# A change to a kernel

A Trainium2 kernel in raw Bass. Each change is traced through the code before it is run; then its result is given, and at the end why.

## The inputs

From the reference program:

~~~python
D_MODEL = 2048
BATCH = 1
SEQ = 512
DEPTH = 1
DEC_BATCH = 1
DEC_SEQ = 64
PAST_LEN = 256
CHUNK = 64
RMS_EPS = 1e-6
ROPE_BASE = 10000.0
MIX_WIDTH = D_MODEL
RET_WIDTH = MIX_WIDTH // 2
RET_HEADS = 8
RET_DV = RET_WIDTH // RET_HEADS
RET_DK = RET_DV
MLSTM_WIDTH = MIX_WIDTH - RET_WIDTH
MLSTM_HEADS = 4
MLSTM_DV = MLSTM_WIDTH // MLSTM_HEADS
MLSTM_DK = MLSTM_DV // 2
IN_SIZES = (RET_HEADS * RET_DK, RET_HEADS * RET_DK, RET_WIDTH, RET_WIDTH,
            MLSTM_HEADS * MLSTM_DK, MLSTM_HEADS * MLSTM_DK, MLSTM_WIDTH, MLSTM_WIDTH,
            MLSTM_HEADS, MLSTM_HEADS)
IN_COLS = sum(IN_SIZES)
PEER_HEADS = 8
PEER_QDIM = 256
N_KEYS = 128
N_EXPERTS = N_KEYS * N_KEYS
PEER_TOPK = 16
EXPERT_BLOCK = 128
PLE_DIM = 256
kernel_name = 'hymba_retention_mlstm_peer_stream_step'
_drawn_inputs = setup_inputs
def setup_inputs(seed: int = 0) -> dict:
    key = jax.random.key(seed)
    ks = jax.random.split(key, 32)
    def nrm(k, shape, scale):
        return scale * jax.random.normal(k, shape, jnp.float32)
    b_gates = jnp.concatenate([
        nrm(ks[10], (DEPTH, MLSTM_HEADS), 0.1),
        jnp.linspace(3.0, 6.0, MLSTM_HEADS, dtype=jnp.float32)[None, :] + nrm(ks[11], (DEPTH, MLSTM_HEADS), 0.1)],
        axis=-1)
    return {
        'x_prompt': nrm(ks[0], (BATCH, SEQ, D_MODEL), 1.0),
        'x_sample': nrm(ks[1], (DEC_BATCH, DEC_SEQ, D_MODEL), 1.0),
        'p_prompt': nrm(ks[2], (DEPTH, BATCH, SEQ, PLE_DIM), 1.0),
        'p_sample': nrm(ks[3], (DEPTH, DEC_BATCH, DEC_SEQ, PLE_DIM), 1.0),
        'state_ret': nrm(ks[4], (DEPTH, DEC_BATCH, RET_HEADS, RET_DK, RET_DV), 1.0),
        'state_mlstm_C': nrm(ks[5], (DEPTH, DEC_BATCH, MLSTM_HEADS, MLSTM_DK, MLSTM_DV), 0.5),
        'state_mlstm_n': nrm(ks[6], (DEPTH, DEC_BATCH, MLSTM_HEADS, MLSTM_DK), 0.5),
        'state_mlstm_m': nrm(ks[7], (DEPTH, DEC_BATCH, MLSTM_HEADS), 1.0),
        'g_mix': 1.0 + nrm(ks[8], (DEPTH, D_MODEL), 0.05),
        'w_in': nrm(ks[9], (DEPTH, D_MODEL, IN_COLS), D_MODEL ** -0.5),
        'b_gates': b_gates,
        'g_ret': 1.0 + nrm(ks[12], (DEPTH, RET_WIDTH), 0.05),
        'g_mlstm': 1.0 + nrm(ks[13], (DEPTH, MLSTM_WIDTH), 0.05),
        'w_out': nrm(ks[14], (DEPTH, MIX_WIDTH, D_MODEL), MIX_WIDTH ** -0.5),
        'g_ffn': 1.0 + nrm(ks[15], (DEPTH, D_MODEL), 0.05),
        'w_peer_q': nrm(ks[16], (DEPTH, D_MODEL, PEER_HEADS * PEER_QDIM), D_MODEL ** -0.5),
        'peer_keys1': nrm(ks[17], (DEPTH, N_KEYS, PEER_QDIM // 2), (PEER_QDIM // 2) ** -0.5),
        'peer_keys2': nrm(ks[18], (DEPTH, N_KEYS, PEER_QDIM // 2), (PEER_QDIM // 2) ** -0.5),
        'peer_u': nrm(ks[19], (DEPTH, N_EXPERTS, D_MODEL), D_MODEL ** -0.5),
        'peer_v': nrm(ks[20], (DEPTH, N_EXPERTS, D_MODEL), 0.5),
        'g_ple': 1.0 + nrm(ks[21], (DEPTH, D_MODEL), 0.05),
        'w_ple_gate': nrm(ks[22], (DEPTH, D_MODEL, D_MODEL), D_MODEL ** -0.5),
        'w_ple_proj': nrm(ks[23], (DEPTH, PLE_DIM, D_MODEL), PLE_DIM ** -0.5),
        'g_final': 1.0 + nrm(ks[24], (D_MODEL,), 0.05),
    }
def setup_inputs(seed=0):
    import zlib
    import numpy as np
    out = dict(_drawn_inputs(seed))
    spreads = {}
    factors = {'g_ple': 6.676}
    for name, (base, spread) in spreads.items():
        noise = np.random.default_rng([zlib.crc32(name.encode()), seed]).standard_normal(out[name].shape)
        drawn = base * np.exp(spread * noise) if base else spread * noise
        out[name] = __import__('jax').numpy.asarray(drawn.astype(out[name].dtype))
    for name, factor in factors.items():
        out[name] = (out[name] * factor).astype(out[name].dtype)
    return out
~~~

## The kernel

This version passes the check below. Parts that the changes do not touch are left out, as marked.

~~~python
from collections import Counter, deque
from contextlib import ExitStack
import numpy as np
import concourse.bass as bass
from concourse import mybir
F32 = mybir.dt.float32
U32 = mybir.dt.uint32
ALU = mybir.AluOpType
ACT = mybir.ActivationFunctionType
AX_X = mybir.AxisListType.X
P = 128
D = 2048
KT = D // P
PROMPT, SAMPLE = 512, 64
NB = PROMPT // P + 1
SB = NB - 1
PAST = 256
EPS = 1e-6
RH, RD = 8, 128
MH, MK, MV = 4, 128, 256
RW, MW = RH * RD, MH * MV
ZC = 4 * RW + 2 * MH * MK + 2 * MW
Z_RQ, Z_RK, Z_RV = 0, RW, 2 * RW
Z_MQ = 3 * RW
Z_MK = Z_MQ + MH * MK
Z_MV = Z_MK + MH * MK
Z_RG = Z_MV + MW
Z_MO = Z_RG + RW
GROUPS = [[0], [1, 2], [3, SB]]
MAXB = 2
WQ = 4
KQ = KT // WQ
CG = 512
ZG = ZC // CG
DG = D // CG
G_RV, G_MK, G_MV, G_RG, G_MO = 6, 8, 10, 10, 12
IN_COL = [CG * i for i in range(6)] + [4 * RW + CG * i for i in range(4)] + [3 * RW, 3 * RW + CG] + [6 * RW, 6 * RW + CG]
EH, NKEY, TOPK = 8, 128, 16
HH = 2 * EH
NPICK = EH * TOPK
PAIRS = 4
PP = NPICK // PAIRS
PLE = 256
PK = PLE // P
GRP = 8
DEEP = 4
LAG = 12
ROWS = [NPICK // 2 if t == SB else NPICK for t in range(NB)]
ROW0 = [sum(ROWS[:t]) for t in range(NB)]
NROWS = sum(ROWS)
EMBEDS = [[1, 2, 3, 0], [SB]]
HALF = RD // 2
DENSE = [1, 2]
TOKENS = len(DENSE) * P
BATCH = 4
NBATCH = TOKENS // BATCH
PER = P // BATCH
VT = 4
NVG = NKEY // VT
CHUNK = 8
NCHUNK = NKEY // CHUNK
WRITE = 4
ALONE = (128, 384)
CHAIN_AT = {0: (-89, 4.0), 1: (12, 4.7), 2: (138, 8.7)}
EMBED_AT = {0: (533, 1.05), 1: (700, 1.0)}
FIRST_PICK = {1: 4.0, 2: 10.0}
LATE_PICKS = {1: [(131, 10), (148, 16), (170, 18), (200, 18), (222, 18), (246, 18), (270, 18)],
              2: [(402, 9), (424, 18), (450, 20), (472, 9), (481, 9), (490, 9), (499, 9)]}
BUILD_AT = ((352, 0.9), (390, 0.36))
DENSE_AT = (404.6, 4.0)
GROUP_ROWS = (538, 11.9)
def in_at(g, x):
    return CHAIN_AT[g][0] + 5 + CHAIN_AT[g][1] * x
def paired(what, g):
    return g > 0 and what in ("in", "out")
def done_at(g, i):
    return 2 * (i // 2) + 2 + 0.1 * (i % 2) if g else i + 1
def out_at(g, x):
    return in_at(g, ZG) + 1 + CHAIN_AT[g][1] * x
def turned_at(g, q):
    if g:
        return (out_at(g, 2.6), out_at(g, 2.7), q_at(g, 0.3), q_at(g, 0.55))[q]
    return out_at(g, q + 1.6) if q < DG - 1 else q_at(g, 0.55)
def q_at(g, x):
    return out_at(g, DG) + CHAIN_AT[g][1] * x
def pick_at(g, i, j, x):
    if g == 0:
        return q_at(0, 1.5 + x) if i == 0 else 11 * (i - 1) + 11 * x
    if i == j == 0:
        return q_at(g, 1.5) + FIRST_PICK[g] * x
    at, width = LATE_PICKS[g][PAIRS * j + i - 1]
    return at + width * x
def pick_turns(g):
    return [(i, j) for j in range(len(GROUPS[g])) for i in range(PAIRS)]
def build_at(d, x):
    return BUILD_AT[d][0] + BUILD_AT[d][1] * x
def dense_at(x):
    return DENSE_AT[0] + DENSE_AT[1] * x
def embed_at(e, x):
    return EMBED_AT[e][0] + EMBED_AT[e][1] * x
def group_at(i, x):
    return GROUP_ROWS[0] + GROUP_ROWS[1] * i + x
def last_at(x):
    return embed_at(1, x)
PAIR_ROWS = [(0, 1, 16), (1, 1, 8), (2, 1, 5), (3, 1, 4), (4, 1, 3), (5, 3, 2), (8, 8, 1)]
NC = sum(n * w for _, n, w in PAIR_ROWS)
LOWEST = -3.0e38
FAR = 1.0e30
LOG_GAMMA = np.log(1.0 - 2.0 ** (-5.0 - np.arange(RH)))
M_FAR, M_ID, M_KEEP, M_FOLD = 0, P, 2 * P, 3 * P
M_IOTA = 4 * P
M_GAM = M_IOTA + P
M_ONE = M_GAM + 2 * 2 * RH
M_ROPE = M_ONE + 1
NMISC = M_ROPE + NB * RD
def constants():
    inv = np.float32(10000.0) ** (-np.arange(HALF, dtype=np.float32) / np.float32(HALF))
    pos = np.concatenate([np.arange(PROMPT), PAST + np.arange(SAMPLE), PAST + np.arange(SAMPLE)]).astype(np.float32)
    ang = (pos[:, None] * inv[None, :]).astype(np.float32)
    rope = np.stack([np.cos(ang), np.sin(ang)], 1).astype(np.float32)
    rope = rope.reshape(NB, P, RD).transpose(1, 0, 2).reshape(P, NB * RD)
    i = np.arange(P)
    far = np.where(i[:, None] <= i[None, :], 0.0, FAR)
    keep = (i[:, None] <= i[None, :]).astype(float)
    fold = (i[:, None] % SAMPLE == i[None, :] % SAMPLE).astype(float)
    iota = np.broadcast_to(np.arange(P), (P, P))
    gam = []
    for n in (P, SAMPLE):
        up = np.exp((i[:, None] + 1.0) * LOG_GAMMA[None, :])
        down = np.where(i[:, None] < n, np.exp(-(i[:, None] + 1.0) * LOG_GAMMA[None, :]), 0.0) * RD ** -0.5
        gam += [up, down]
    misc = np.concatenate([far, np.eye(P), keep, fold, iota] + gam + [np.ones((P, 1)), rope], 1)
    return {"c_misc": misc.astype(np.float32)}
class Order:
    def __init__(self, nc, eng, name):
        self.eng, self.sem, self.n = eng, nc.alloc_semaphore(name), 0
    def did(self, ins):
        self.n += 1
        ins.then_inc(self.sem, 1)
    def wait(self):
        self.eng.wait_ge(self.sem, self.n)
class Beside:
    def __init__(self, program):
        self.program, self.at = program, -1e9
    def upto(self, point):
        while self.program is not None and self.at <= point:
            try:
                self.at = next(self.program)
            except StopIteration:
                self.program = None
    def finish(self):
        self.upto(1e9)
def braid(*programs):
    live = [[-1e9, i, p] for i, p in enumerate(programs)]
    while live:
        first = min(live, key=lambda x: (x[0], x[1]))
        yield first[0]
        try:
            first[0] = max(first[0], next(first[2]))
        except StopIteration:
            live = [x for x in live if x is not first]
def gather_order():
    later = deque()
    for t in range(NB):
        for _ in range(LAG if t in DENSE else 3):
            if later and later[0][0] == "v":
                yield later.popleft()
        yield "c", t
        for u in range(ROW0[t], ROW0[t] + ROWS[t]):
            yield "u", u
            if t not in DENSE:
                later.append(("v", u))
            elif u % GRP == GRP - 1:
                later.append(("w", u // GRP))
            if later:
                what, x = later[0]
                if u >= (x if what == "v" else x * GRP) + LAG:
                    yield later.popleft()
    yield from later
def ring_plan():
    plan, last, filled, arrivals, turn, n = {}, {}, {}, Counter(), Counter(), 0
    draining = False
    for what, x in gather_order():
        if what == "w":
            continue
        at = ROW0[x] if what == "c" else x
        n += 1
        if at < ALONE[0]:
            part, slots = "first", (0, 1, 2, 3) if what != "v" else (4, 5, 6, 7)
        elif at < ALONE[1]:
            part, slots = "alone", (0, 1, 2, 3, 4, 5)
        else:
            part, slots = "last", (0, 1, 2) if what != "v" else (3, 4, 5)
        if draining:
            slot = min(range(6), key=lambda k: filled[k])
        else:
            slot = slots[turn[part, slots] % len(slots)]
        turn[part, slots] += 1
        filled[slot] = n
        draining = draining or (what == "u" and x == NROWS - 1)
        arrivals[slot] += 1
        plan[what, x] = (slot, arrivals[slot], last.get(slot))
        last[slot] = (what, x)
    return plan
def ring_ends():
    plan, ends = ring_plan(), {}
    for n, (what, x) in enumerate(gather_order()):
        if what != "w":
            ends[plan[what, x][0]] = (n, what, x)
    return [(slot, what, x) for n, slot, what, x in sorted((n, slot, what, x) for slot, (n, what, x) in ends.items()) if slot < 6]
def v_rows(x):
    return sum(max(0, min(x, ROW0[t] + ROWS[t]) - ROW0[t]) for t in range(NB) if t not in DENSE)
def block_of(row):
    return max(t for t in range(NB) if ROW0[t] <= row)
class Products:
    def __init__(self):
        self.use0, self.mm0, self.rounds = {}, {}, []
        mm = firsts = 0
        order = []
        for g, grp in enumerate(GROUPS):
            order += [("in", g, ZG, len(grp)), ("out", g, DG, len(grp)), ("q", g, DG, 4)]
        order.append(("ple", 0, DG, len(EMBEDS[0])))
        for what, g, groups, per in order:
            self.use0[what, g], self.mm0[what, g] = len(self.rounds), mm
            for i in range(groups):
                mm += per
                if paired(what, g) and i % 2 == 0:
                    firsts += 1
                    self.rounds.append(("first", firsts))
                else:
                    self.rounds.append(("mm", mm))
    def end(self, what, g):
        groups = ZG if what == "in" else DG
        return self.rounds[self.use0[what, g] + groups - 1][1]
class Counts:
    def __init__(self):
        self.quarter0, self.stat = {}, {}
        quarters = 0
        for what, g in [("mix", 0), ("ffn", 0), ("mix", 1), ("ffn", 1), ("mix", 2), ("ffn", 2),
                        ("ple", 0), ("ple", 1)]:
            n = len(EMBEDS[g] if what == "ple" else GROUPS[g])
            self.quarter0[what, g] = quarters
            quarters += 4 * n
            for j in range(n):
                self.stat[what, g, j] = len(self.stat)
    def quarters(self, what, g):
        n = len(EMBEDS[g] if what == "ple" else GROUPS[g])
        return self.quarter0[what, g] + 4 * n
def blocks_before(g):
    return sum(len(x) for x in GROUPS[:g])
def embed_base(e):
    return sum(len(x) for x in EMBEDS[:e])
def z_count(g, i, j):
    n = len(GROUPS[g])
    return (ZG - 2) * blocks_before(g) + (i if i < G_RG else i - 2) * n + j + 1
def rg_count(g, i, j):
    return 2 * blocks_before(g) + (i - G_RG) * len(GROUPS[g]) + j + 1
def build(nc, a, out):
    with ExitStack() as ctx:
        def sb(name, shape, dt=F32):
            return ctx.enter_context(nc.sbuf_tensor(name, shape, dt))
        def sem(name):
            return nc.alloc_semaphore(name)
# ... lines 264 to 266 left out
        W = sb("W", [P, KT, CG])
# ... lines 268 to 283 left out
        stat = sb("stat", [P, 120])
        dots = sb("dots", [P, DEEP, GRP])
        gel = sb("gel", [P, DEEP, GRP])
        wts = sb("wts", [P, DEEP, GRP])
        hss, hms, hrt, hrd = (sb(x, [P, RH + MH]) for x in ("hss", "hms", "hrt", "hrd"))
        dens = sb("dens", [P, 4, MH])
        psum = ctx.enter_context(nc.psum_tensor("psum", [P, 8, 512], F32))
        s_keep = nc.dram_tensor("s_scratch", (P, RW), F32, kind="Internal").ap()
        c_keep = nc.dram_tensor("c_scratch", (P, MW), F32, kind="Internal").ap()
        h_keep = nc.dram_tensor("h_scratch", (P, D), F32, kind="Internal").ap()
        a_keep = nc.dram_tensor("a_scratch", (NCHUNK, NKEY, TOKENS, CHUNK), F32, kind="Internal").ap()
        plan = ring_plan()
        def bank(n, width=512):
            return psum[:, n, 0:width]
# ... lines 298 to 300 left out
        X = arena[:, X0:X0 + 10240]
        B0 = X0 + 10240
        def hslot(t):
            at = (0, B0, B0 + D, 0, D)[t]
            return arena[:, at:at + D]
        def z(g, j, c0, c1):
            if g == 2:
                at = X0 + 3 * RW if j else (X0 if c0 < 3 * RW else -3 * RW)
            else:
                at = X0 + j * ZC
            return arena[:, at + c0:at + c1]
        def eslot(t):
            return (0, 1, 2, 3, 0)[t]
        def aT(k, j):
            return actT[:, k, j * P:(j + 1) * P] if j < MAXB else more[:, j - MAXB, k, :]
        def heads(ap, n):
            return ap.rearrange("p (h l) -> p h l", h=n)
        def xa(g, j):
            return hslot(0) if g == 0 else z(g, j, Z_RK, Z_MQ)
        def v_qkT(g):
            return heads(z(g, 0, Z_RG, Z_MO), 2 * MH)
        def v_rope(g, i):
            return z(g, 0, Z_MO + 512 * i, Z_MO + 512 * (i + 1)).rearrange("p (s h e) -> p s h e", s=2, h=4)
        def v_sT(g, f):
            return heads(z(g, 1, Z_RG + 512 * f, Z_RG + 512 * (f + 1)), 4)
        def v_S(g):
            return heads(z(g, 1, Z_MO, ZC), RH)
        def v_rowA(g):
            return z(g, 0, Z_MO, Z_MO + len(GROUPS[g]) * P)[0:MH, :]
        def v_rowE(g, i, j=0, blocks=None):
            n = len(GROUPS[g])
            at = Z_MO + MAXB * P + (i * n + j) * P
            return z(g, 0, at, at + (blocks or n) * P)[0:MH, :]
        def v_mT(g):
            return heads(z(g, 0, Z_RK, Z_RV), 2 * MH)
        def v_C(g):
            return heads(z(g, 0, Z_RV, Z_MQ), MH)
        def v_C0(g, t):
            return heads(z(g, 0, Z_MO, ZC), MH) if t == SB else v_C(g)
        def v_qhT(g):
            return heads(z(g, 1, Z_RK, Z_RK + 512), MH)
        def v_smT(g):
            return heads(z(g, 1, Z_RK + 512, Z_RK + 1024), MH)
        def v_dw(g):
            return z(g, 1, Z_RV, Z_RV + 512)
        def v_mixT(g, j):
            return heads(z(g, j, Z_RK, Z_MQ), KT)
        late = ring[:, 6:8, :].rearrange("p s d -> p (s d)")
        late_sc = late[:, 0:HH * P].rearrange("p (x t) -> p x t", x=HH)
        def q_parts(g):
            n = len(GROUPS[g])
            big, small = (B0, D) if g == 0 else (X0, X0 + 5632)
            qT = arena[:, big:big + 4 * n * P].rearrange("p (c t) -> p c t", c=4)
            big += 4 * n * P
            sc = arena[:, big:big + HH * n * P].rearrange("p (x t) -> p x t", x=HH)
            big += HH * n * P
            return qT, sc, big, small
        def kept_sc(g, i):
            at = (3 - i) * 4 * P
            home = hslot(SB) if g == 1 else actT[:, :, :].rearrange("p k t -> p (k t)")[:, 2048:4096]
            return home[:, at:at + 4 * P].rearrange("p (x t) -> p x t", x=4)
        def pair_sc(g, i, j):
            if g and j:
                return late_sc[:, 4 * i:4 * i + 4, :]
            if g and i:
                return kept_sc(g, i)
            return q_parts(g)[1][:, 4 * i:4 * i + 4, 0:P]
        def pick_parts(g, i, j):
            away_ = g > 0 and i + j > 0
            home = late if away_ else arena
            if away_:
                big, small = HH * P, HH * P + P + 4 * NC
            else:
                _, _, big, small = q_parts(g)
            sizes = [("sc2", P, big), ("cand", 2 * NC, big + P), ("cidx", 2 * NC, big + P + 2 * NC)]
            for name, size in [("hot", TOPK * NC), ("cand2", NC), ("top", 4 * TOPK), ("topi", 4 * TOPK), ("ti", 4 * TOPK),
                               ("best", PP), ("besti", PP), ("bestf", PP), ("sm0", PP), ("sm1", PP), ("ef", PP), ("sums", 4)]:
                sizes.append((name, size, small))
                small += size
            return {name: home[:, at:at + size] for name, size, at in sizes}
        wp = X[:, 0:2 * D].rearrange("p (k d) -> p k d", k=PK)
        more = X[:, 2 * D:4 * D].rearrange("p (j k t) -> p j k t", j=2, k=KT)
        pin = late[:, 0:NB * PLE].rearrange("p (b c) -> p b c", c=PLE)
        pT = late[:, 2 * D - NB * PLE:2 * D].rearrange("p (k t) -> p k t", k=PK)
        sig = late[:, 0:D].rearrange("p (i c) -> p i c", i=4)
        def hrow(t):
            return X[:, 4 * D:5 * D] if t == 0 else hslot(t)
        Wf = W[:, :, :].rearrange("p k c -> p (k c)")
        def halves(ap):
            return [ap[SAMPLE * b:SAMPLE * (b + 1)] for b in range(2)]
        def every_second(ap, b):
            return ap.rearrange("p (a b c) -> p a b c", b=2, c=CG)[:, :, b, :]
        h2, sig2 = hslot(SB)[:, 0:2 * CG], hslot(SB)[:, 2 * CG:4 * CG]
        gf2 = late[:, 0:2 * CG]
        ends = ring_ends()
        def w_row(k):
            if k < WQ or k >= 12:
                return Wf[:, k % 12 * D:(k % 12 + 1) * D]
            if k < 6:
                return X[:, (k - 2) * D:(k - 1) * D]
            return ring[:, ends[k - 6][0], :]
        def build_parts(d):
            home = X if d else Wf
            parts = {name: home[:, P * i:P * (i + 1)] for i, name in enumerate(("first_u", "second_u", "first_f", "second_f"))}
            parts["indexT"], parts["weightT"] = home[:, 4 * P:6 * P], home[:, 6 * P:7 * P]
            return parts
        def hot1(b):
            at = 1024 + b % 2 * 512
            return (X if b >= PER else Wf)[:, at:at + 512].rearrange("p (t i) -> p t i", t=BATCH)
        def hot2(b):
            at = 2048 + b % 2 * 512
            return (X if b >= PER else Wf)[:, at:at + 512].rearrange("p (t i) -> p t i", t=BATCH)
        def a_stage(w):
            at = 3072 + w % 2 * 2048
            home = X if w * WRITE >= PER else Wf
            return home[:, at:at + 2048].rearrange("p (c t k) -> p c t k", c=NCHUNK, k=CHUNK)
        def v_tiles(m):
            return (Wf if m % 2 == 0 else X[:, 0:VT * D]).rearrange("p (x d) -> p x d", x=VT)
        def a_chunk(c):
            home = X[:, 8192:10240] if c % 2 else actT[:, :, :].rearrange("p k t -> p (k t)")[:, 0:2048]
            return home.rearrange("p (t k) -> p t k", k=CHUNK)
        grows, krows = ring[0:KT, 0, 0:4 * P], ring[:, 1, 0:2 * P]
        prod, counts = Products(), Counts()
        mprev = stat[0:MH, 100:100 + NB]
        kept = stat[0:MH, 106:108]
        def ncol(i, c):
            return stat[:, 4 * i + c:4 * i + c + 1]
        def rs_of(what, g, j):
            return ncol(counts.stat[what, g, j], 3)
        def fin_cols(c):
            return stat[:, 60:76].rearrange("p (f c) -> p f c", c=4)[:, :, c]
        def fcol(i, c):
            return stat[:, 60 + 4 * i + c:61 + 4 * i + c]
        misc_in, keys_in, gr_in, wg_in, small_in, h_kept, sS_in, sC_in, s_out, c_out, n_out, m_out = (
            sem(x) for x in ("misc_in", "keys_in", "gains_in", "gate_w_in", "small_in", "h_kept", "S_in", "C_in",
                             "S_out", "C_out", "n_out", "m_out"))
        h_in, c0_in = sem("h_in"), sem("C_sample_in")
        x_in, hx_in = [sem("x_in0"), sem("x_in1")], [sem("hx_in0"), sem("hx_in1")]
        landed = [sem(f"w_landed{q}") for q in range(WQ)]
        used = [sem(f"w_used{q}") for q in range(WQ)]
        mm = sem("products")
        z_taken, rg_taken, added, q_taken, scored, s_taken, sc_free = (
            sem(x) for x in ("z_taken", "rg_taken", "h_added", "q_taken", "scored", "s_taken", "sc_free"))
        g_t, g_c, k_t, k_c = sem("gains_turned"), sem("gains_copied"), sem("keys_turned"), sem("keys_copied")
        n_sq, n_ms, n_rt, n_rs, n_tr, n_cp, rsg_r = (
            sem("n_" + x) for x in ("squared", "mean", "rooted", "inverted", "turned", "copied", "decays"))
        g_mm, g_b, g_tr, g_row, r_dve, r_act, r_mm, r_cols = (
            sem("g_" + x) for x in ("mm", "biased", "turned", "rows", "rdve", "ract", "rmm", "cols"))
        roped, tq, te, ps_r, s_r, po_r, pu_r, su, o_c, sq_r, ms_r, rt_r, rd_r, or_n = (
            sem("r_" + x) for x in ("roped", "turned", "te", "scores", "masked", "out", "upd", "s_new", "out_c", "sq",
                                    "mean", "root", "inv", "normed"))
        tm, te_m, mxb, qh, th, te_h, wk, dwx, dwe, ps_m, s_m, po_m, pu_a, pu_b, cu_a, cu, sq_m, ms_m, rt_m, rd_m, om_c = (
            sem("l_" + x) for x in ("turned", "te", "max_bcast", "qhat", "turned_h", "te_h", "wkey", "dw_x", "dw", "scores",
                                    "masked", "out", "upd_a", "upd_b", "c_new_a", "c_new", "sq", "mean", "root", "inv", "out_c"))
        sgd, ob_r, ob_m, pt_r, pt_m, mc_r, mc_m = (
            sem("b_" + x) for x in ("sig_r", "obuf_r", "obuf_m", "turned_r", "turned_m", "copied_r", "copied_m"))
        exq, exd, moved = sem("exp_ready"), sem("exp_done"), sem("scores_moved")
        picked = [sem(f"picked{t}") for t in range(NB)]
        ring_in = [sem(f"ring_in{i}") for i in range(8)]
        split, index_t, index_c, away, hots1, hots, a_mm, a_c, d_done, d_add = (
            sem("d_" + x) for x in ("split", "index_turned", "index_copied", "away", "hots1", "hots2", "a_mm", "a_copied",
                                    "product", "added"))
        a_out = [sem(f"d_a_out{i}") for i in range(2)]
        chunk_in, tiles_in = [sem("d_chunk0"), sem("d_chunk1")], [sem("d_tiles0"), sem("d_tiles1")]
        u_used, v_used, gelud, weighted, c_ready, zeroed, folded, f_mm = (
            sem("x_" + x) for x in ("u_used", "v_used", "gelu", "weighted", "c_ready", "zeroed", "folded", "fold_mm"))
# ... lines 467 to 472 left out
        def row_landed(k):
            if k < WQ or k >= 12:
                return landed[k % 12], 16 * (prod.use0["ple", 0] + DG + k // 12 + 1)
            if k < 6:
                return chunk_in[k % 2], 16 * (NCHUNK // 2 + 1)
            if k < 8:
                return tiles_in[k % 2], 16 * (VT * NVG // 2 + 1)
            if k < 10:
                return a_out[k % 2], 16 * (NBATCH // WRITE // 2 + 1)
            return x_in[k % 2], loads_of(k % 2, len(GROUPS) - 1) + 16
        f0 = y0 = len(EMBEDS[0])
        dve_o, act_o = Order(nc, nc.vector, "dve_order"), Order(nc, nc.scalar, "act_order")
        def w_pair(q):
            return W[:, q * KQ:(q + 1) * KQ, :].rearrange("p (k h) c -> p k (h c)", k=2)
        def load_w(sp, w, what, g, groups=None, after_first=None):
            wv = w.rearrange("(k p) c -> p k c", p=P)
            for i in groups or range(ZG if what == "in" else DG):
                U = prod.use0[what, g] + i
# ... lines 491 to 506 left out
        def load_x(sp, t, dst, done):
            if t < SB:
                sp.dma_start(dst, a["x_prompt"][0, t * P:(t + 1) * P, :]).then_inc(done, 16)
            else:
                for c in range(2):
                    sp.dma_start(dst[c * SAMPLE:(c + 1) * SAMPLE, :], a["x_sample"][0]).then_inc(done, 16)
        def loads_of(j, g, first=0):
            return 16 * sum((2 if GROUPS[x][j] == SB else 1) for x in range(first, g + 1) if j < len(GROUPS[x]))
# ... lines 515 to 528 left out
            def residual():
                if g:
                    sp.wait_ge(pt_r, 2 * (b0 + n))
                    sp.wait_ge(pt_m, 2 * (b0 + n))
                    for j, t in enumerate(grp):
                        load_x(sp, t, hslot(t), hx_in[j])
# ... lines 535 to 537 left out
        def sp_embed(sp):
            sp.wait_ge(d_done, 4 * (NVG - 1))
            load_w(sp, a["w_ple_gate"][0], "ple", 0, range(0, 1))
            sp.wait_ge(d_done, 4 * NVG)
            sp.wait_ge(h_kept, 16)
            sp.dma_start(hrow(0), h_keep).then_inc(h_in, 16)
            for k in range(PK):
                sp.dma_start(wp[:, k, :], a["w_ple_proj"][0, k * P:(k + 1) * P, :]).then_inc(wp_in, 16)
            load_w(sp, a["w_ple_gate"][0], "ple", 0, range(1, DG))
# ... lines 547 to 566 left out
        def load_p(sp):
            for j, t in enumerate(EMBEDS[0] + EMBEDS[1]):
                if t < SB:
                    sp.dma_start(pin[:, j, :], a["p_prompt"][0, 0, t * P:(t + 1) * P, :]).then_inc(p_in, 16)
                else:
                    for c in range(2):
                        sp.dma_start(pin[c * SAMPLE:(c + 1) * SAMPLE, j, :], a["p_sample"][0, 0]).then_inc(p_in, 16)
        def load_tiles(sp, m):
            for x in range(VT):
                e0 = (m * VT + x) * NKEY
                sp.dma_start(v_tiles(m)[:, x, :], a["peer_v"][0, e0:e0 + NKEY, :]).then_inc(tiles_in[m % 2], 16)
# ... lines 578 to 604 left out
        def sync(sp):
            sp_chain(sp, 0)
            sp_chain(sp, 1)
            sp_chain(sp, 2)
            sp_dense(sp)
            sp_embed(sp)
            sp_last(sp)
            sp.wait_ge(s_out, 16 * 2 + 32 + 32)
            sp.wait_ge(c_out, 16 * 2 + 32)
            sp.wait_ge(n_out, 32)
            sp.wait_ge(m_out, 32)
            sp.wait_ge(y_out, 16 * SB + 32)
# ... lines 617 to 649 left out
        def pe_turn(pe, what, g, q, j, n, src, dst_bank):
            for x in range(4):
                k = 4 * q + x
                ins = pe.transpose(bank(dst_bank)[:, x * P:(x + 1) * P], src[:, k * P:(k + 1) * P], ident)
            ins.then_inc(n_tr, 1)
        def act_turned(act, what, g, q, j, n, gain, src_bank):
            act.wait_ge(n_tr, counts.quarter0[what, g] + q * n + j + 1)
            for x in range(4):
                k = 4 * q + x
                ins = act.activation(aT(k, j), bank(src_bank)[:, x * P:(x + 1) * P], ACT.Identity, scale=gT[:, gain, k:k + 1])
            ins.then_inc(n_cp, 1)
        def dve_rs(dve, i, at, x):
            yield at(x)
            dve.wait_ge(n_sq, i + 1)
            dve.tensor_scalar(ncol(i, 1), ncol(i, 0), 1.0 / D, EPS, ALU.mult, ALU.add).then_inc(n_ms, 1)
            yield at(x + 0.1)
            dve.wait_ge(n_rt, i + 1)
            dve.reciprocal(ncol(i, 3), ncol(i, 2)).then_inc(n_rs, 1)
        def pe_product(pe, what, g, n, lhs, room, at, side=None, beside=None):
# ... lines 669 to 723 left out
            def lhs(k, j):
                if k % 4 == 0 and k not in waited:
                    waited.add(k)
                    pe.wait_ge(n_cp, counts.quarter0["mix", g] + max(k // 4 + 1, 2 if g else 1) * n)
                return aT(k, j)
            def room(i, j):
                if i >= 2 and G_RG <= i - 2 < G_MO:
                    pe.wait_ge(rg_taken, rg_count(g, i - 2, j))
                elif i >= 2:
                    pe.wait_ge(z_taken, z_count(g, i - 2, j))
            def at(x):
                return in_at(g, x)
            side = pe_product(pe, "in", g, n, lhs, room, at, braid(pe_gates(pe, g), pe_rows(pe, g), pe_ret(pe, g), pe_mlstm(pe, g)))
            side.finish()
        def pe_gates(pe, g):
            n = len(GROUPS[g])
            yield in_at(g, 0.5)
            pe.wait_ge(n_cp, counts.quarters("mix", g))
            pe.wait_ge(wg_in, 16)
            pe.wait_ge(k_c, 1)
            for j in range(n):
                for k in range(KT):
                    ins = pe.matmul(bank(7)[:, j * 2 * MH:(j + 1) * 2 * MH], aT(k, j), wg[:, k, :], start=(k == 0), stop=(k == KT - 1))
            ins.then_inc(g_mm, 1)
# ... lines 748 to 763 left out
        def pe_ret(pe, g):
            grp, n, b0 = GROUPS[g], len(GROUPS[g]), blocks_before(g)
            for j, t in enumerate(grp):
                for f in range(2):
# ... lines 768 to 793 left out
                    S = v_S(g)
# ... lines 795 to 888 left out
        def pe_out_side(pe, g):
            yield out_at(g, 0.5)
            pe_mixed(pe, g, 2)
            for q in range(2 if g else DG - 1):
                yield out_at(g, 2.5 if g else q + 1.5)
                pe_h_turn(pe, g, q)
        def pe_h_turn(pe, g, q):
            n, b0 = len(GROUPS[g]), blocks_before(g)
            for j, t in enumerate(GROUPS[g]):
                pe.wait_ge(added, DG * b0 + q * n + j + 1)
                if q >= 2:
                    pe.wait_ge(n_cp, counts.quarter0["ffn", g] + (q - 2) * n + j + 1)
                pe_turn(pe, "ffn", g, q, j, n, hslot(t), (2, 6)[q % 2] + j)
# ... lines 902 to 907 left out
            def lhs(k, j):
                if k in (RH, RH + 4) and k not in waited:
                    waited.add(k)
                    pe.wait_ge(mc_m, 2 * b0 + (1 if k == RH else 2) * n)
                return v_mixT(g, j)[:, k, :]
            def room(i, j):
                if i >= 2:
                    pe.wait_ge(added, DG * b0 + (i - 2) * n + j + 1)
                else:
                    pe.wait_ge(z_taken, z_count(g, ZG - 2 + i, j))
            pe_product(pe, "out", g, n, lhs, room, lambda x: out_at(g, x), pe_out_side(pe, g)).finish()
        def pe_scores(pe, g):
# ... lines 920 to 922 left out
            def score(i):
                for c in range(4):
                    x = HH * g + 4 * i + c
                    pe.wait_ge(q_taken, x + 1)
                    if i >= 2 and c % 2 == 0:
                        pe.wait_ge(s_taken, x - 8 + 2)
                    for j in range(n):
                        at = c % 2 * MAXB * P + j * P
                        ins = pe.matmul(bank(4 + 2 * (i % 2) + c // 2)[:, at:at + P], qT[:, c, j * P:(j + 1) * P],
                                        keysT[:, (c % 2) * P:(c % 2 + 1) * P], start=True, stop=True)
                    ins.then_inc(scored, 1)
            for i in range(DG):
                U = prod.use0["q", g] + i
# ... lines 936 to 959 left out
        def pe_build(pe):
            pe.wait_ge(q_taken, 3 * HH)
            pe.wait_ge(s_taken, 3 * HH)
            for b in range(NBATCH):
# ... lines 964 to 976 left out
                for x in range(BATCH):
                    ins = pe.matmul(bank(b % 4)[:, x * P:(x + 1) * P], hot2(b)[:, x, :], hot1(b)[:, x, :], start=True, stop=True)
                ins.then_inc(a_mm, 1)
        def pe_dense(pe):
            pe.wait_ge(a_c, NBATCH)
# ... lines 982 to 1007 left out
        def pe_embed(pe):
# ... lines 1009 to 1022 left out
            for i in range(DG):
                U = prod.use0["ple", 0] + i
# ... lines 1025 to 1044 left out
            def cols_of(s, b):
                return slice((2 * s + b) * CG, (2 * s + b + 1) * CG)
# ... lines 1047 to 1100 left out
        def act_rs(act, i, src, junk, at, x):
            yield at(x)
            act.activation(junk, src, ACT.Square, accum_out=ncol(i, 0)).then_inc(n_sq, 1)
            yield at(x + 0.05)
            act.wait_ge(n_ms, i + 1)
            act.activation(ncol(i, 2), ncol(i, 1), ACT.Sqrt).then_inc(n_rt, 1)
        def act_in(act, g):
            grp, n, b0 = GROUPS[g], len(GROUPS[g]), blocks_before(g)
            def at(x):
                return in_at(g, x)
# ... lines 1111 to 1168 left out
        def act_ret(act, g):
            grp, n, b0 = GROUPS[g], len(GROUPS[g]), blocks_before(g)
            qkT, S = v_qkT(g), v_S(g)
            for j, t in enumerate(grp):
                for f in range(2):
# ... lines 1174 to 1184 left out
                    for h in range(4):
                        L = SAMPLE if t == SB else P
# ... lines 1187 to 1285 left out
        def act_sample_states(act):
            for f in range(2):
                yield in_at(2, 7.5 + f)
                act.wait_ge(s_out, 32 + 16 * (f + 1))
                act.dma_start(v_S(2)[:, 4 * f:4 * f + 4, :], a["state_ret"][0, 0, 4 * f:4 * f + 4].rearrange("h k v -> k h v")).then_inc(sS_in, 16)
            yield in_at(2, 9.2)
            act.wait_ge(r_mm, 3)
            act.wait_ge(roped, 2 * NB)
            act.dma_start(v_C0(2, SB), a["state_mlstm_C"][0, 0].rearrange("h k v -> k h v")).then_inc(c0_in, 16)
        def act_mixed(act, g):
            grp, n, b0 = GROUPS[g], len(GROUPS[g]), blocks_before(g)
            def turned_tiles(j, t, k0, src_bank, done):
                for x in range(4):
                    k = k0 + x
                    src, dst = bank(src_bank)[:, x * P:(x + 1) * P], v_mixT(g, j)[:, k, :]
                    if t == SB:
                        src = src[:, 0:SAMPLE].rearrange("p (o l) -> p o l", o=1).to_broadcast([P, 2, SAMPLE])
                        dst = dst.rearrange("p (o l) -> p o l", o=2)
                    ins = act.activation(dst, src, ACT.Identity, scale=gT[:, 3, k:k + 1])
                ins.then_inc(done, 1)
# ... lines 1306 to 1319 left out
        def act_scores(act, g):
# ... lines 1321 to 1324 left out
            def turned(q):
                for j in range(n):
                    act_turned(act, "ffn", g, q, j, n, 1, (2, 6)[q % 2] + j)
            def exps():
                for at, (i, j) in enumerate(pick_turns(g)):
                    yield pick_at(g, i, j, 0.62)
                    x = PAIRS * b0 + at
                    s = pick_parts(g, i, j)[f"sm{x % 2}"]
                    act.wait_ge(exq, x + 1)
                    act.activation(s, s, ACT.Exp).then_inc(exd, 1)
# ... lines 1335 to 1366 left out
            def move():
                yield max(q_at(g, DG + 1.5), ALONE[0] + 0.6)
                act.wait_ge(s_taken, HH * (g + 1))
                if g == 1:
                    act.wait_ge(v_used, v_rows(ROW0[1]))
                    act.wait_ge(picked[0], PAIRS)
                else:
                    act.wait_ge(picked[2], PAIRS)
                    act.wait_ge(mm, prod.end("q", 2))
                for i in range(1, PAIRS):
                    act.copy(kept_sc(g, i), sc[:, 4 * i:4 * i + 4, 0:P])
                act.copy(late_sc, sc[:, :, P:2 * P]).then_inc(moved, 1)
            yield from braid(scores(), exps(), move()) if g else braid(scores(), exps())
        def act_build(act):
            def hot(d, b):
                if b % PER == 0:
                    act.wait_ge(index_c, d + 1)
                if b >= 2:
                    act.wait_ge(a_mm, b - 1)
                for x in range(BATCH):
                    t = b % PER * BATCH + x
                    ins = act.activation(hot1(b)[:, x, :], iota_p, ACT.Abs, bias=build_parts(d)["indexT"][:, t:t + 1], scale=-1.0)
                ins.then_inc(away, 1)
                act.wait_ge(away, b + 1)
                act.activation(hot1(b), hot1(b), ACT.Relu, bias=1.0, scale=-1.0).then_inc(hots1, 1)
            for d in range(len(DENSE)):
# ... lines 1393 to 1398 left out
                for i in range(PER):
# ... lines 1400 to 1403 left out
                    yield build_at(d, i + 1.2)
                    act.wait_ge(a_mm, b + 1)
                    w, t0 = b // WRITE, b % WRITE * BATCH
                    if w >= 2 and t0 == 0:
# ... lines 1408 to 1410 left out
        def act_keep(act):
            yield ALONE[0] + 0.3
            act.wait_ge(v_used, v_rows(ROW0[1]))
            act.dma_start(h_keep, hslot(0)).then_inc(h_kept, 16)
        def act_p(act):
            yield dense_at(NVG - 2.8)
            act.wait_ge(p_t, 1)
            act.copy(pT[:, :, SB * P:NB * P], heads(bank(6)[:, 0:PK * P], PK)).then_inc(p_c, 1)
            yield dense_at(NVG - 1.8)
            act.wait_ge(p_t, 2)
            act.copy(pT[:, :, 0:SB * P], psum[:, 6:8, :]).then_inc(p_c, 1)
        def act_embed(act):
            ts, n = EMBEDS[0], len(EMBEDS[0])
            def at(x):
                return embed_at(0, x)
# ... lines 1426 to 1493 left out
        def act_chain(act, g):
            return braid(act_in(act, g), act_rows(act, g), act_ret(act, g), act_ret_norm(act, g), act_mlstm(act, g), act_mixed(act, g), act_scores(act, g))
        def act_finals(act):
            yield in_at(2, 4)
            act.wait_ge(r_dve, 3 * 3)
            with nc.allow_non_contiguous_dma(reason="four numbers"):
                act.dma_start(out["m_prompt"][0].rearrange("o h -> h o"), kept[:, 0:1]).then_inc(m_out, 16)
                act.dma_start(out["m_sample"][0].rearrange("o h -> h o"), kept[:, 1:2]).then_inc(m_out, 16)
        def act_rows_gelu(act):
            for u in range(NROWS):
                if u % GRP == GRP - 1:
                    n = u // GRP
                    yield u
                    act.wait_ge(u_used, GRP * (n + 1))
                    if n >= DEEP:
                        act.wait_ge(weighted, n - DEEP + 1)
                    act.activation(gel[:, n % DEEP, :], dots[:, n % DEEP, :], ACT.Gelu).then_inc(gelud, 1)
# ... lines 1511 to 1527 left out
            def at(x):
                return in_at(g, x)
# ... lines 1530 to 1542 left out
        def dve_rows(dve, g):
            grp, n, b0 = GROUPS[g], len(GROUPS[g]), blocks_before(g)
            o = dve_o
            T = n * P
            def at(x):
                return in_at(g, x)
# ... lines 1549 to 1551 left out
            def v3(ap):
                return ap.rearrange("p (b l) -> p b l", b=n)
# ... lines 1554 to 1642 left out
        def dve_ret(dve, g):
            for j, t in enumerate(GROUPS[g]):
                for f in range(2):
                    r, x0 = 2 * t + f, 6 + 2 * j + f
                    yield in_at(g, x0 + 0.4)
                    dve.wait_ge(ps_r, r + 1)
                    if r > 1:
                        dve.wait_ge(po_r, r - 1)
                    dve.tensor_tensor(v_sT(g, f), heads(bank(6), 4),
                                      keep.rearrange("p (o l) -> p o l", o=1).to_broadcast([P, 4, P]), ALU.mult).then_inc(s_r, 1)
        def dve_ret_norm(dve, g):
            for j, t in enumerate(GROUPS[g]):
                x0 = 7 + 2 * j
                yield in_at(g, x0 + 1.1)
                dve.wait_ge(sq_r, 2 * t + 2)
                dve.tensor_scalar(hms[:, 0:RH], hss[:, 0:RH], 1.0 / RD, EPS, ALU.mult, ALU.add).then_inc(ms_r, 1)
                yield in_at(g, x0 + 1.3)
                dve.wait_ge(rt_r, t + 1)
                if t:
                    dve.wait_ge(or_n, t)
                dve.reciprocal(hrd[:, 0:RH], hrt[:, 0:RH]).then_inc(rd_r, 1)
# ... lines 1664 to 1670 left out
                def c_part(h0):
                    for h in (h0, h0 + 1):
                        src = bank(2)[:, h % 2 * MV:(h % 2 + 1) * MV]
                        if t:
                            ins = dve.scalar_tensor_tensor(out=C[:, h, :], in0=v_C0(g, t)[:, h, :], scalar=cdbc[:, j, h:h + 1],
                                                           in1=src, op0=ALU.mult, op1=ALU.add)
                        else:
                            ins = dve.tensor_copy(C[:, h, :], src)
                        if h == h0:
                            o.did(ins)
                    return ins
# ... lines 1682 to 1781 left out
        def sixteen(dve, vals, idx, src, spare):
            o = dve_o
            o.did(dve.max(vals[:, 0:8], src))
            o.wait()
            o.did(dve.max_index(idx[:, 0:8], vals[:, 0:8], src))
            o.did(dve.match_replace(spare, vals[:, 0:8], src, LOWEST))
            o.wait()
            o.did(dve.max(vals[:, 8:16], spare))
            o.wait()
            return dve.max_index(idx[:, 8:16], vals[:, 8:16], spare)
# ... lines 1792 to 1797 left out
                def split(name, **dims):
                    return parts[name].rearrange("p (a b) -> p a b", **dims)
# ... lines 1800 to 1840 left out
                if x >= 2:
                    dve.wait_ge(exd, x - 1)
                dve.tensor_tensor(sm, best, best[:, :, 0:1].to_broadcast([P, 2, TOPK]), ALU.subtract).then_inc(exq, 1)
                o.did(dve.tensor_copy(bestf, parts["besti"].bitcast(U32)))
                for e in range(2):
                    yield pick_at(g, i, j, 0.65 + 0.12 * e)
                    o.wait()
                    bf = bestf[:, e * TOPK:(e + 1) * TOPK].rearrange("p (k o) -> p k o", o=1)
                    io = iota.rearrange("p (o c) -> p o c", o=1)
                    o.did(dve.tensor_tensor(hot, bf.to_broadcast([P, TOPK, NC]), io.to_broadcast([P, TOPK, NC]), ALU.is_equal))
                    o.wait()
                    o.did(dve.tensor_tensor(hot, hot, cidx[:, e:e + 1, :].to_broadcast([P, TOPK, NC]), ALU.mult))
                    o.wait()
                    o.did(dve.tensor_reduce(ef[:, e * TOPK:(e + 1) * TOPK], hot, AX_X, ALU.add))
                yield pick_at(g, i, j, 0.9)
                o.wait()
                es = eslot(t)
                mine = slice(i * PP, (i + 1) * PP)
                o.did(dve.tensor_copy(eidx[:, es, mine], ef))
                dve.wait_ge(exd, x + 1)
                o.did(dve.tensor_reduce(sums[:, 0:2], sm, AX_X, ALU.add))
                o.wait()
                o.did(dve.reciprocal(sums[:, 2:4], sums[:, 0:2]))
                o.wait()
                ins = dve.tensor_tensor(gate[:, es, mine].rearrange("p (h k) -> p h k", k=TOPK), sm,
                                        sums[:, 2:4].rearrange("p (h o) -> p h o", o=1).to_broadcast([P, 2, TOPK]), ALU.mult)
                if t == SB and i == PAIRS - 1:
                    o.did(ins)
                    o.wait()
                    o.did(dve.tensor_copy(eidx[SAMPLE:P, es, 0:NPICK // 2], eidx[SAMPLE:P, es, NPICK // 2:]))
                    o.wait()
                    ins = dve.tensor_copy(gate[SAMPLE:P, es, 0:NPICK // 2], gate[SAMPLE:P, es, NPICK // 2:])
                ins.then_inc(picked[t], 1)
        def dve_build(dve):
            o = dve_o
            for d, t in enumerate(DENSE):
                parts = build_parts(d)
                yield build_at(d, -2)
                if d:
                    dve.wait_ge(moved, 2)
                    dve.wait_ge(picked[3], 1)
                else:
                    dve.wait_ge(mm, prod.end("q", 2))
                dve.wait_ge(weighted, (ROW0[t] + ROWS[t]) // GRP)
                o.wait()
                o.did(dve.tensor_scalar(parts["first_u"].bitcast(U32), eidx[:, eslot(t), :], 7, None, ALU.logical_shift_right))
                o.did(dve.tensor_scalar(parts["second_u"].bitcast(U32), eidx[:, eslot(t), :], NKEY - 1, None, ALU.bitwise_and))
                o.wait()
                o.did(dve.tensor_copy(parts["first_f"], parts["first_u"].bitcast(U32)))
                dve.tensor_copy(parts["second_f"], parts["second_u"].bitcast(U32)).then_inc(split, 1)
                for i in range(PER):
                    b = d * PER + i
                    yield build_at(d, i)
                    if i == 0:
                        dve.wait_ge(index_c, d + 1)
                    if b >= 2:
                        dve.wait_ge(a_mm, b - 1)
                    for x in range(BATCH):
                        at = i * BATCH + x
                        ins = dve.tensor_scalar(hot2(b)[:, x, :], iota_p, parts["indexT"][:, P + at:P + at + 1],
                                                parts["weightT"][:, at:at + 1], ALU.is_equal, ALU.mult)
                    ins.then_inc(hots, 1)
        def dve_dense(dve):
            dve_waited = False
            for m in range(NVG):
                for i in range(4):
                    yield dense_at(m + 0.25 * (i + 1))
                    at = 4 * m + i
                    if not dve_waited:
                        dve.wait_ge(added, DG * NB)
                        dve_waited = True
                    dve.wait_ge(d_done, at + 1)
                    if m:
                        dve.wait_ge(d_add, at - 3)
                    hc = hslot(DENSE[i // 2])[:, i % 2 * 1024:(i % 2 + 1) * 1024].rearrange("p (b c) -> p b c", b=2)
                    dve.tensor_tensor(hc, psum[:, at % 3 * 2:at % 3 * 2 + 2, :], hc, ALU.add).then_inc(d_add, 1)
        def dve_embed(dve):
            ts, n = EMBEDS[0], len(EMBEDS[0])
            def at(x):
                return embed_at(0, x)
            for j in range(n):
                yield from dve_rs(dve, counts.stat["ple", 0, j], at, 2.22 + 0.5 * j)
            for i in range(DG):
                for j, t in enumerate(ts):
                    x = i * n + j
                    yield group_at(i, 0.1 + 0.3 * j)
                    dve.wait_ge(e_sig, x + 1)
                    dve.wait_ge(e_proj, x + 1)
                    dve.tensor_tensor(sig[:, x % 4, :], bank(4 + j), sig[:, x % 4, :], ALU.mult).then_inc(e_mul, 1)
                    yield group_at(i, 0.2 + 0.3 * j)
                    dve.wait_ge(e_mul, x + 1)
                    hc = hrow(t)[:, i * CG:(i + 1) * CG]
                    dve.tensor_tensor(hc, hc, sig[:, x % 4, :], ALU.add).then_inc(e_add, 1)
        def dve_last(dve):
            o = dve_o
            yield last_at(1.2)
            dve.wait_ge(f_sq, f0)
            dve.tensor_scalar(fin_cols(1), fin_cols(0), 1.0 / D, EPS, ALU.mult, ALU.add).then_inc(f_ms, 1)
            yield last_at(1.9)
            dve.wait_ge(f_mm, 1)
            for b in range(2):
                src = psum[SAMPLE * b:SAMPLE * (b + 1), 2:6, :].rearrange("p (a b) c -> p a b c", b=2)[:, :, b, :]
                ins = dve.tensor_copy(halves(h2)[b].rearrange("p (a c) -> p a c", c=CG), src)
                if b == 0:
                    o.did(ins)
            ins.then_inc(folded, 1)
            dve.wait_ge(f_rt, 1)
            dve.reciprocal(fin_cols(3), fin_cols(2)).then_inc(f_rs, 1)
            yield from dve_rs(dve, counts.stat["ple", 1, 0], last_at, 2.02)
            yield last_at(3.6)
            dve.wait_ge(f_rs, 1)
            dve.wait_ge(gf_in, 16)
# ... lines 1953 to 1975 left out
        def dve_chain(dve, g):
            return braid(dve_in(dve, g), dve_rows(dve, g), dve_rope(dve, g), dve_ret(dve, g), dve_ret_norm(dve, g),
                         dve_mlstm(dve, g), dve_gating(dve, g), dve_out(dve, g), dve_picks(dve, g))
        def dve_gather(dve):
            last = 0
            for what, x in gather_order():
# ... lines 1982 to 1997 left out
                if what == "w":
                    t = block_of(x * GRP)
                    yield last + 0.5
                    dve.wait_ge(gelud, x + 1)
                    mine = gate[:, eslot(t), x * GRP - ROW0[t]:(x + 1) * GRP - ROW0[t]]
                    dve.tensor_tensor(mine, gel[:, x % DEEP, :], mine, ALU.mult).then_inc(weighted, 1)
                    continue
                t = block_of(x)
                n, c = x // GRP, x % GRP
                slot, arrival, _ = plan[what, x]
                if what == "u":
# ... lines 2009 to 2016 left out
                else:
                    yield last + 0.5
                    if c == 0:
                        dve.wait_ge(gelud, n + 1)
                        dve.tensor_tensor(wts[:, n % DEEP, :], gel[:, n % DEEP, :], gate[:, eslot(t), x - ROW0[t]:x - ROW0[t] + GRP],
                                          ALU.mult).then_inc(weighted, 1)
                        dve.wait_ge(weighted, n + 1)
# ... lines 2024 to 2028 left out
        def vector(dve):
            dve.wait_ge(misc_in, 16)
            Beside(braid(dve_gather(dve), dve_chain(dve, 0), dve_chain(dve, 1), dve_chain(dve, 2),
                         dve_build(dve), dve_dense(dve), dve_embed(dve), dve_last(dve))).finish()
# ... lines 2033 to 2038 left out
_INS = ["x_prompt", "x_sample", "p_prompt", "p_sample", "state_ret", "state_mlstm_C", "state_mlstm_n", "state_mlstm_m",
        "g_mix", "w_in", "b_gates", "g_ret", "g_mlstm", "w_out", "g_ffn", "w_peer_q", "peer_keys1", "peer_keys2",
        "peer_u", "peer_v", "g_ple", "w_ple_gate", "w_ple_proj", "g_final"]
_OUTS = [("y_prompt", (1, PROMPT, D)), ("y_sample", (1, SAMPLE, D)),
         ("ret_prompt", (1, 1, RH, RD, RD)), ("C_prompt", (1, 1, MH, MK, MV)), ("n_prompt", (1, 1, MH, MK)), ("m_prompt", (1, 1, MH)),
         ("ret_sample", (1, 1, RH, RD, RD)), ("C_sample", (1, 1, MH, MK, MV)), ("n_sample", (1, 1, MH, MK)), ("m_sample", (1, 1, MH))]
def kernel(**inputs):
# ... lines 2046 to 2049 left out
    for name, value in [(n, inputs[n]) for n in _INS] + list(constants().items()):
        v = np.ascontiguousarray(value)
        arrays[f"in_{name}"] = v
        a[name] = nc.dram_tensor(f"in_{name}", v.shape, mybir.dt.from_np(v.dtype), kind="ExternalInput").ap()
    for name, shape in _OUTS:
        out[name] = nc.dram_tensor(f"out_{name}", shape, F32, kind="ExternalOutput").ap()
# ... lines 2056 to 2059 left out
~~~

## The check

Each version is built for the chip and then run in the instruction-level simulator with its race detector on. The run must end, and the outputs must be finite and agree with the reference within bounds. A version can fail by a data race, a semaphore race, a deadlock, NaN or inf, wrong values, a read of memory that it has not written, or a refusal by the build. The simulator fills memory that was never written with NaN and refuses most reads of bytes that still belong to an earlier tile.

## Change 1, to the kernel above

~~~diff
--- before.py
+++ after.py
@@ -60,13 +60,14 @@
 CHUNK = 8
 NCHUNK = NKEY // CHUNK
 WRITE = 4
-ALONE = (128, 384)
+ALONE = (128, 392)
+HOTS = 4
 CHAIN_AT = {0: (-89, 4.0), 1: (12, 4.7), 2: (138, 8.7)}
 EMBED_AT = {0: (533, 1.05), 1: (700, 1.0)}
 FIRST_PICK = {1: 4.0, 2: 10.0}
 LATE_PICKS = {1: [(131, 10), (148, 16), (170, 18), (200, 18), (222, 18), (246, 18), (270, 18)],
               2: [(402, 9), (424, 18), (450, 20), (472, 9), (481, 9), (490, 9), (499, 9)]}
-BUILD_AT = ((352, 0.9), (390, 0.36))
+BUILD_AT = ((352, 0.9), (387.2, 0.52))
 DENSE_AT = (404.6, 4.0)
 GROUP_ROWS = (538, 11.9)
 def in_at(g, x):
@@ -408,7 +409,7 @@
             at = 1024 + b % 2 * 512
             return (X if b >= PER else Wf)[:, at:at + 512].rearrange("p (t i) -> p t i", t=BATCH)
         def hot2(b):
-            at = 2048 + b % 2 * 512
+            at = (2048, 2560, 7168, 7680)[b % HOTS]
             return (X if b >= PER else Wf)[:, at:at + 512].rearrange("p (t i) -> p t i", t=BATCH)
         def a_stage(w):
             at = 3072 + w % 2 * 2048
@@ -1893,8 +1894,8 @@
                     yield build_at(d, i)
                     if i == 0:
                         dve.wait_ge(index_c, d + 1)
-                    if b >= 2:
-                        dve.wait_ge(a_mm, b - 1)
+                    if i >= HOTS:
+                        dve.wait_ge(a_mm, b - HOTS + 1)
                     for x in range(BATCH):
                         at = i * BATCH + x
                         ins = dve.tensor_scalar(hot2(b)[:, x, :], iota_p, parts["indexT"][:, P + at:P + at + 1],
~~~

### Trace

1. Hunks:
   - `ALONE` goes from (128, 384) to (128, 392). This feeds `ring_plan`, so ring slots 0..5 for rows 384..391 and the later slot turns.
   - `HOTS = 4` is a new constant.
   - `BUILD_AT[1]` goes from (390, 0.36) to (387.2, 0.52), which moves the second dense block's build steps in every braid that uses `build_at(1, x)`.
   - `hot2` goes from two slots to four, at columns 2048, 2560, 7168 and 7680 of `Wf` or `X`.
   - The `a_mm` wait in `dve_build` goes from `b >= 2: b - 1` to `i >= HOTS: b - HOTS + 1`.

2. Ring slots. `ROW0` = 0, 128, 256, 384, 512. With 392, `c` 3, u384..391 and v384..391 take slots 0..5; later u rows take 0..2 and v rows 3..5. Can mixing u and v in one slot lock the ring? `last[slot]` names the immediately previous occupant in `gather_order`, and `arrivals` counts that slot's fills. v384 comes after u396 and needs only group 48, u384..391, which is earlier. Each fill therefore depends on earlier entries only. `ring_ends` still finds slots 0..5: about 12 v rows remain after u575, and the draining rule picks the oldest slot each time. gpsimd's own waits are left out.

3. `hot2` space. `Wf` has 16*512 = 8192 columns, so 7680+512 = 8192 fits. `a_stage` ends at 3072+2048+2048 = 7168 and `hot1` occupies 1024..2047. No overlap.
   - For d=0, `Wf[7168:8192]` is the last W quarter, whose reader is a product; `dve.wait_ge(mm, prod.end("q", 2))` closes it.
   - For d=1, `X[7168:8192]` is block SB's z columns 4096..5119 (`Z_MV`). The group 2 picks end at 5632+1238 = 6870, below 7168. `moved` at 2 follows `act.wait_ge(mm, prod.end("q", 2))`, later on PE than the mLSTM products.
   - Later tile loads are in `sp_dense`, left out.

4. `hot2` reuse. d=0, i=4, b=4 writes slot 0 after `a_mm >= 1`, when batch 0 is done. i=31 writes slot 3 after `a_mm >= 28`, when b=27 is done. d=1, i=0..3 (b=32..35) write X slots not yet used by this build. i=4, b=36 waits `a_mm >= 33`, so b=32 is done. The counts match four slots. `hot1` keeps its own ACT wait `act.wait_ge(a_mm, b - 1)`.

5. Timing of the second build. `dve_build` yields `build_at(1, -2)` = 387.2 - 1.04 = 386.16; before, it was 390 - 0.72 = 389.28. Its block then issues `dve.wait_ge(weighted, (ROW0[t] + ROWS[t]) // GRP)` with t=2: (256+128)/8 = 48. Which instruction brings `weighted` to 48, and on which engine? In `dve_gather`, entry `("w", x)` does `dve.tensor_tensor(mine, ...).then_inc(weighted, 1)`, and v rows with c == 0 do likewise, both on DVE. Block 2 is in `DENSE`, so its last group is `("w", 47)`.

6. Where does `("w", 47)` stand? `later` is popped when `u >= x * GRP + LAG` = 376+12 = 388. The extra pops before `c` 3 apply only to heads equal to "v", and w46 went at u380. So w47 follows u388. It is emitted after `yield last + 0.5`, about 388.5 when `last` is the current u row. The assignment of `last` is left out; `act_rows_gelu` yields `u` on the same scale.

7. `braid` runs the program with the smallest point first. With 389.28, w47 at 388.5 preceded the build's wait. With 386.16, the wait for 48 is emitted first, between u386 and u387. Groups 0..46 give `weighted` = 47 by then. Could another engine supply the 48th? Printed increments of `weighted` are only the two DVE lines, and group 48 and later come after w47. DVE's queue is strict FIFO by the Trainium skill, so the wait stands in front of u387, u388 and w47, the only way to its own release.

8. Does d=0 show the same? It waits for 256/8 = 32, w31 comes after u260, and 352 - 1.8 = 350.2 is later. Fine there. The other d=1 waits, `moved` 2 and `picked[3]` 1, depend on work placed near 345 or earlier and are met.

9. Weighing: the four `hot2` slots and the ring turns hold up. The earlier build point puts a DVE wait ahead of the DVE instruction that satisfies it, on every schedule, unless the unseen `last` runs more than two rows behind u. DVE stops at `weighted` = 47, and gather, dense and embedding never proceed. The forecast is a hang.

Verdict before the run: it deadlocks (chance of passing: 7 in 100).

### Result

The version deadlocked.

~~~text
DeadlockException: Deadlock detected!
simulate(): machine quiescent with 7 timeline(s) still parked — deadlock:
  Core 0: DVE waits for an instruction of its own.
  Core 0: DVE is stuck at I-12832 (EventSemaphore, just before kernel.py:1887): x_weighted (Sem230) is 47 and must be >= 48. DVE I-12856 (TensorTensor, kernel.py:2004) would add 1, but comes 21 instructions after this wait, on the same engine; 24 more instructions would add to it.
  Core 0: ACT is stuck at I-8740 (TensorCopy, kernel.py:1396): d_index_turned (Sem212) is 1 and must be >= 2. PE I-4946 (Matmult, kernel.py:973) would add 1, but comes 3 instructions after I-4943, where PE is stuck.
  Core 0: PL is stuck at I-17393 (RegisterMove, just before kernel.py:649): x_u_used (Sem227) is 387 and must be >= 390. DVE I-19400 (ISA, kernel.py:2016) would add 1, but comes 6 instructions after I-12832, where DVE is stuck; 188 more instructions would add to it.
  Core 0: SP is stuck at I-622 (DMACopy, kernel.py:588): d_a_copied (Sem218) is 32 and must be >= 36. ACT I-8759 (TensorCopy, kernel.py:1410) would add 1, but comes 14 instructions after I-8740, where ACT is stuck; 31 more instructions would add to it.
  Core 0: PE is stuck at I-4943 (EventSemaphore, just before kernel.py:972): d_split (Sem211) is 1 and must be >= 2. DVE I-12837 (TensorCopy, kernel.py:1891) would add 1, but comes 4 instructions after I-12832, where DVE is stuck.
~~~

## Trying a fix

Steps 5 to 7 found it. The build's wait, placed at 386.16, needs `x_weighted` 48 while it is 47, and the `TensorTensor` that adds the 48th is `("w", 47)`, 21 instructions later on DVE. `x_u_used` at 387 confirms that u386 was the last row emitted before the wait.

~~~diff
--- before.py
+++ after.py
@@ -1877,5 +1877,5 @@
             for d, t in enumerate(DENSE):
                 parts = build_parts(d)
-                yield build_at(d, -2)
+                yield max(build_at(d, -2), ROW0[t] + ROWS[t] - GRP + LAG + 1)
                 if d:
                     dve.wait_ge(moved, 2)
~~~

The second build now opens at 384 - 8 + 12 + 1 = 389, behind w47 at about 388.5; the first stays at 350.2. `braid` keeps the larger point, so steps 0 to 3 follow at 389 and step 31 stays at 403.32, before dense at 405.6. ACT's next gelu, at 391, still comes after that opening. The left-out SP waits over the two new `hot2` slots remain the main risk, a modest one. Chance of passing: 80 in 100.

The patched version passed the check.

The run confirms that opening the second build behind w47 removes the deadlock and that no other fault shows up in the simulator; it was not run on a chip. The patch cures the emission order. It gives up most of the earlier opening: the opening sits at 389 instead of 386.16, against 389.28 before the change, and steps 0 to 3 bunch there. The `hot2`, `ALONE` and slope edits stay, none of them tested alone.

## Why change 1 failed

The deciding rule is that a wait on an in-order engine must be emitted after every increment it needs from that same engine. `braid` emits the smaller key first, and the semaphore does not enter into that choice. The rule comes from the code and from the Trainium skill: VectorE's queue is strict FIFO. A chip would therefore hang on the same wait.

Before the change the opening key was 390 - 0.72 = 389.28, and that start alone kept it behind w47.

The trace in hindsight. Steps 5 to 7 decided it. The 24 further increments in the message are groups 48 to 71, as step 7's later groups require.

Step 3 is inexact: `Wf[7168:8192]` is only the second half of the last W quarter, 6144..8191, and the same wait closes it. One figure in step 8 is a little low: "near 345 or earlier". `move` for g=2 yields at `q_at(2, 5.5)` = 300.6 + 47.85 = 348.45, still before 386.16, so its conclusion stands.

The doubt over the left-out assignment of `last` (steps 6 and 9) is settled for this order. Ring reuse and the clearance before tile loads rested partly on left-out lines. The patched version keeps those edits, and the simulator raised nothing there.

To carry over. When a wait in a braided program on an in-order engine is moved earlier, or an increment it needs is moved later, compute the emission key of each increment its waits need on that same engine, and check that it still comes first.
